# A change to a kernel

A Trainium2 kernel in raw Bass. Each change is traced through the code before it is run; then its result is given, and at the end why.

## The inputs

From the reference program:

~~~python
D_MODEL = 1024
BATCH = 1
SEQ = 256
DEPTH = 1
CHUNK = 64
DN_HEADS = 8
DN_HEAD_DIM = 64
DN_WIDTH = DN_HEADS * DN_HEAD_DIM
CONV_WIDTH = 4
POOL_GROUPS = 4
POOL_WINDOWS = (2, 4, 8, 16)
POOL_WIDTH = D_MODEL // 2
POOL_GROUP_DIM = POOL_WIDTH // POOL_GROUPS
N_BRANCH = 2
IN_WIDTH = 3 * DN_WIDTH + DN_WIDTH + 2 * DN_HEADS + POOL_WIDTH + N_BRANCH * D_MODEL
N_EXPERTS = 32
TOP_K = 4
D_FF = D_MODEL
SWIGLU_LIMIT = 7.0
SWIGLU_ALPHA = 1.702
NORM_EPS = 1e-6
kernel_name = "hybrid_deltanet_pool_moe_block"
_drawn_inputs = setup_inputs
def setup_inputs(seed: int = 0) -> dict:
    key = jax.random.key(seed)
    ks = jax.random.split(key, 24)
    f32 = jnp.float32
    nrm = lambda k, shape, s: jax.random.normal(k, shape, f32) * s
    dt = jnp.exp(jax.random.uniform(ks[4], (DEPTH, DN_HEADS), f32,
                                    math.log(1e-3), math.log(1e-1)))
    return {
        "x": jax.random.normal(ks[0], (BATCH, SEQ, D_MODEL), f32),
        "g_mix": 1.0 + nrm(ks[1], (DEPTH, D_MODEL), 0.02),
        "w_in": nrm(ks[2], (DEPTH, D_MODEL, IN_WIDTH), D_MODEL ** -0.5),
        "conv_w": nrm(ks[3], (DEPTH, CONV_WIDTH, 3 * DN_WIDTH), CONV_WIDTH ** -0.5),
        "a_log": jnp.log(jax.random.uniform(ks[5], (DEPTH, DN_HEADS), f32, 1.0, 16.0)),
        "dt_bias": dt + jnp.log(-jnp.expm1(-dt)),
        "dn_norm": 1.0 + nrm(ks[6], (DEPTH, DN_HEAD_DIM), 0.02),
        "w_up_a": nrm(ks[7], (DEPTH, DN_WIDTH, D_MODEL), DN_WIDTH ** -0.5),
        "pool_w": nrm(ks[8], (DEPTH, POOL_GROUPS, POOL_GROUP_DIM, POOL_GROUP_DIM), POOL_GROUP_DIM ** -0.5),
        "pool_scale": 1.0 + nrm(ks[9], (DEPTH, POOL_WIDTH), 0.02),
        "w_up_b": nrm(ks[10], (DEPTH, POOL_WIDTH, D_MODEL), POOL_WIDTH ** -0.5),
        "w_out": nrm(ks[11], (DEPTH, D_MODEL, D_MODEL), D_MODEL ** -0.5),
        "g_ffn": 1.0 + nrm(ks[12], (DEPTH, D_MODEL), 0.02),
        "w_router": nrm(ks[13], (DEPTH, D_MODEL, N_EXPERTS), D_MODEL ** -0.5),
        "b_router": nrm(ks[14], (DEPTH, N_EXPERTS), 0.01),
        "w_gate_up": nrm(ks[15], (DEPTH, N_EXPERTS, D_MODEL, 2 * D_FF), D_MODEL ** -0.5),
        "b_gate_up": nrm(ks[16], (DEPTH, N_EXPERTS, 2 * D_FF), 0.01),
        "w_down": nrm(ks[17], (DEPTH, N_EXPERTS, D_FF, D_MODEL), D_FF ** -0.5),
        "b_down": nrm(ks[18], (DEPTH, N_EXPERTS, D_MODEL), 0.01),
        "g_final": 1.0 + nrm(ks[19], (D_MODEL,), 0.02),
    }
def setup_inputs(seed=0):
    import zlib
    import numpy as np
    out = dict(_drawn_inputs(seed))
    spreads = {}
    factors = {'dn_norm': 2.827,
     'b_gate_up': 8.0,
     'b_down': 24.017,
     'g_final': 23.0,
     'pool_scale': 3.717,
     'b_router': 3.071}
    for name, (base, spread) in spreads.items():
        noise = np.random.default_rng([zlib.crc32(name.encode()), seed]).standard_normal(out[name].shape)
        drawn = base * np.exp(spread * noise) if base else spread * noise
        out[name] = __import__('jax').numpy.asarray(drawn.astype(out[name].dtype))
    for name, factor in factors.items():
        out[name] = (out[name] * factor).astype(out[name].dtype)
    return out
~~~

## The kernel

This version passes the check below. Parts that the changes do not touch are left out, as marked.

~~~python
from contextlib import ExitStack
import concourse.bass as bass
import numpy as np
from concourse import mybir
F32 = mybir.dt.float32
F32R = mybir.dt.float32r
I32 = mybir.dt.int32
ALU = mybir.AluOpType
ACT = mybir.ActivationFunctionType
AX = mybir.AxisListType
P = 128
D = 1024
L = 256
TT = L // P
KD = D // P
HEADS, HD = 8, 64
HP = HEADS // 2
C = 64
NCH = L // C
SLOTS = HP * NCH
HALF = SLOTS // 2
DN = HEADS * HD
TAPS = 4
POOLS = (2, 4, 8, 16)
UPAD = 16
E = 32
TOP_K = 4
F = D
LIMIT, ALPHA = 7.0, 1.702
EPS = 1e-6
CAP = 64
ROUNDS = L // CAP
UNIT = 2 * D
GU_UNITS = KD
WD_UNITS = F // P // 2
UNITS = GU_UNITS + WD_UNITS
RING = 16
BATCH = 4
GROUP = 4
assert GROUP * UNITS % RING == 0 and E % GROUP == 0
LEVELS = (2, 4, 8, 16, 32)
# ... lines 42 to 48 left out
NCONST = _at
# ... lines 50 to 54 left out
NPARAM = _at
MARK, GONE = -3.2e38, -3.3e38
# ... lines 57 to 62 left out
    def put(name, value):
        a, w = CONSTS[name]
        t[:, a:a + w] = value
# ... lines 66 to 87 left out
GROUPS = ([("k", K0), ("k", K0 + 256), ("q", Q0), ("q", Q0 + 256), ("v", V0), ("v", V0 + 256),
           ("u", U0), ("u", U0 + 256)] + [("gb", GB0 + 256 * i) for i in range(4)]
          + [("z", Z0), ("z", Z0 + 256)] + [("ga", GA0 + 256 * i) for i in range(4)])
W_SLOTS = 3
POOL_GROUPS = 8
WUSE = ([("in", g) for g in range(len(GROUPS))] + [("pool", 0), ("pool", 1)]
        + [("ub", i) for i in range(4)] + [("ua", i) for i in range(4)]
        + [("wo", i) for i in range(4)])
W_ON_DVE = ("ub", "ua", "wo")
def wuse(kind, i):
    n = WUSE.index((kind, i))
    dve = kind in W_ON_DVE
    return n, sum((k in W_ON_DVE) == dve for k, _ in WUSE[:n + 1])
JOBS = ([(n, h) for n in ("KT", "VT", "KK", "KQ", "AT") for h in (0, 1)]
# ... lines 102 to 108 left out
JOB = {j: n for n, j in enumerate(JOBS)}
# ... lines 110 to 112 left out
    order = []
    def jobs(*names):
        order.extend(("job",) + n for n in names)
    def filler(count=1):
        order.extend(b for b in [next(blocks, None) for _ in range(count)] if b)
# ... lines 118 to 151 left out
ORDER = schedule()
def on_act(job):
    return job[0][0:2] in ("KT", "VT", "AT", "TN", "NT", "WT", "U", "O")
def act_number(job):
    return sum(on_act(j) for j in JOBS[:JOB[job] + 1])
def build_program(nc, x, consts, params, w_in, pool_w, w_up_a, w_up_b, w_out, w_router,
                  w_gate_up, b_gate_up, w_down, b_down, g_final, out):
    with ExitStack() as ctx:
        below = GU_UNITS * UNIT
        with nc.sbuf_tensor("below_rounded", [P, below], F32):
            with nc.sbuf_tensor("rounded", [P, WD_UNITS * UNIT + (2 + 4 + 8) * D], F32R) as rounded:
                pass
        place, used = {}, [-below]
        def sb(name, shape, dt=F32):
            place[name] = used[0]
            used[0] += -(-int(np.prod(shape[1:])) // 8) * 8
            return ctx.enter_context(nc.sbuf_tensor(name, shape, dt))
        def rounded_at(name, first, size):
            return rounded[:, place[name] + first:place[name] + first + size]
        def sem(name):
            return ctx.enter_context(nc.semaphore(name))
        ps = ctx.enter_context(nc.psum_tensor("ps", [P, 8, 512], F32))
        ring = sb("ring", [P, UNITS, UNIT])
        hT = sb("hT", [P, KD, L])
        wring = sb("wring", [P, 2, KD, 256])
# ... lines 177 to 190 left out
        CP = 4 + L
# ... lines 192 to 196 left out
        def slots(at):
            return scr[:, at:at + SLOTS * C].rearrange("p (s n) -> p s n", s=SLOTS)
        Kb, kd, vtok, F1, F2, A, qkT, egr = (slots(o + i * SLOTS * C) for i in range(8))
        o += 8 * SLOTS * C
        LT = [slots(o), slots(0)]
        AT, N = slots(SLOTS * C), slots(2 * SLOTS * C)
        T, ktok = (wout[:, i].rearrange("p (s n) -> p s n", s=SLOTS) for i in range(2))
        def k_rows(a):
            return a.rearrange("p (k n) -> p k n", k=KD)
        wslot = [wring[:, 0], wring[:, 1], k_rows(ring[:, GU_UNITS + 1, :])]
        w_hi = [k_rows(rounded_at("wout", i * D, 2 * D)) for i in (2, 4)]
        w_lo = [k_rows(rounded_at(name, first, 2 * D)) for name, first in (
            ("wring", 0), ("wring", 2 * D), ("ring", (GU_UNITS + 1) * UNIT))]
        hT_hi, hT_lo = k_rows(rounded_at("hT", 0, 2 * D)), k_rows(rounded_at("ring", GU_UNITS * UNIT, 2 * D))
        h_full = k_rows(ring[:, GU_UNITS + 2, :])
        poolw = wout[:, 6, 0:4 * P].rearrange("p (g n) -> p g n", g=4)
        w_ba = k_rows(wout[:, 6, 4 * P:5 * P])
        ba_lo, ba_hi = (k_rows(rounded_at("wout", 6 * D + i * P, P)) for i in (4, 5))
        WT, U = A, AT
        xn = cq.rearrange("p b n -> p (b n)")[:, 0:TT * D].rearrange("p (t n) -> p t n", t=TT)
        sq = TTm.rearrange("p s n -> p (s n)").rearrange("p (b n) -> p b n", b=HP)
        sg = zT[:, 0:2, :]
        zsig = F1.rearrange("p s n -> p (s n)").rearrange("p (b n) -> p b n", b=HP)
        usum = F2.rearrange("p s n -> p (s n)")[:, 0:3 * (UPAD + L)].rearrange("p (g n) -> p g n", g=3)
        gtri = ub.rearrange("p a b n -> p (a b n)")[:, 0:TT * HEADS * P].rearrange(
            "p (t h n) -> p t h n", t=TT, h=HEADS)
        oT = kT
        S, Sg, vnew = state[:, 0], state[:, 1], state[:, 2]
        upa = wring.rearrange("p s k n -> p (s k n)").rearrange("p (k n) -> p k n", k=4)
        upb = ring[:, GU_UNITS + 2:GU_UNITS + 4, :].rearrange("p u n -> p (u n)").rearrange(
            "p (k n) -> p k n", k=4)
        late_slots = wout.rearrange("p (u a) n -> p u (a n)", a=UNIT // D)
        def unit_slot(u):
            s = u % RING
            return ring[:, s, :] if s < UNITS else late_slots[:, s - UNITS, :]
        zx = ub.rearrange("p a b n -> p (a b n)")
        xn2 = zx[:, 0:2048].rearrange("p (t n) -> p t n", t=TT)
        xe = mo[:, 0:512].rearrange("p (k n) -> p k n", k=KD)
        gmin, sig, act_t, act_a, actT, outS = (mo[:, 512 + 512 * i:1024 + 512 * i] for i in range(6))
        ctS = mo[:, 3584:3840]
        selw = mo[:, 3840:4096].rearrange("p (t n) -> p t n", t=TT)
        sel = mo[:, 4096:4224].rearrange("p (t n) -> p t n", t=TT)
        NPOS = ROUNDS * E + 1
        pos = mo[:, 4224:4224 + TT * NPOS].rearrange("p (t n) -> p t n", t=TT)
        comb = mo[:, 4552:4552 + TT * NPOS].rearrange("p (t n) -> p t n", t=TT)
        combT = mo[0:E, 4864:4864 + L]
        rt = mo[:, 5120:6144]
        h2T = hT
        xrows = hT[:, 0:2].rearrange("p k n -> p (k n)")
        wf = wring.rearrange("p s k n -> p (s k n)")
        b_gu = wf[0:1, 0:2 * F]
        b_dn = wf[0:E, 2 * F:3 * F]
        gfin = wf[:, 3 * F:4 * F]
        def cc(name):
            a, w = CONSTS[name]
            return cst[:, a:a + w]
        def pp(name):
            a, w = PARAMS[name]
            return par[:, a:a + w]
        ident, ones, ones_blk, tri, eye = cc("ident"), cc("ones"), cc("ones_blk"), cc("tri"), cc("eye")
        head_sum, head_row = cc("head_sum"), cc("head_row")
        inv_rows = sm[0:HEADS, 256:512]
        ssx, rstd = sm[:, 0:2], sm[:, 2:4]
        half_ss = sm[:, 6:8]
        eps_c = sm[:, 5:6]
        av, ab, sp_, gtok, beta_t = (sm[:, 16 + 16 * i:32 + 16 * i].rearrange("p (t h) -> p t h", t=TT)
                                     for i in range(5))
        ea = sm[:, 96:104]
        colG, colB, colL, eG, bEG, kdf, egl = (sm[:, 112 + 16 * i:128 + 16 * i] for i in range(7))
        x_landed = [sem(f"x_landed{t}") for t in range(TT)]
        tables_landed = sem("tables_landed")
        small_landed = sem("small_landed")
        w_landed = [sem(f"w_landed{s}") for s in range(W_SLOTS)]
        upa_landed, upb_landed, wout_landed = sem("upa_landed"), sem("upb_landed"), sem("wout_landed")
        late_landed = sem("late_landed")
        out_landed = sem("out_landed")
        pads_zeroed = sem("pads_zeroed")
        ss_ready, var_sqrt, rstd_ready = sem("ss_ready"), sem("var_sqrt"), sem("rstd_ready")
        h_hi_ready, h_split = sem("h_hi_ready"), sem("h_split")
        w_hi_ready, w_lo_pool, w_lo_dve = sem("w_hi_ready"), sem("w_lo_pool"), sem("w_lo_dve")
        ba_hi_ready, ba_split = sem("ba_hi_ready"), sem("ba_split")
        xn_ready, xT_done, hT_ready = sem("xn_ready"), sem("xT_done"), sem("hT_ready")
        w_done, w_act, w_dve = sem("w_done"), sem("w_act"), sem("w_dve")
        conv_ready, sig_ready, silu_ready = sem("conv_ready"), sem("sig_ready"), sem("silu_ready")
        sq_ready, sumsq_done, norm_sqrt, normed = (sem("sq_ready"), sem("sumsq_done"),
                                                   sem("norm_sqrt"), sem("normed"))
        ba_done, ba_read, sp_exp, decay_act = sem("ba_done"), sem("ba_read"), sem("sp_exp"), sem("decay_act")
        g_ready, cols_done, cols_ready, cols_exp, cols_all = (sem("g_ready"), sem("cols_done"),
                                                              sem("cols_ready"), sem("cols_exp"), sem("cols_all"))
        rows_done, rows_exp, rows_diff, f_exp, f_ready = (sem("rows_done"), sem("rows_exp"),
                                                          sem("rows_diff"), sem("f_exp"), sem("f_ready"))
        dn_pe, dn_dve, dn_act = sem("dn_pe"), sem("dn_dve"), sem("dn_act")
        tok_scaled, base_ready, lt_ready = sem("tok_scaled"), sem("base_ready"), sem("lt_ready")
        qg_ready, s_ready = sem("qg_ready"), sem("s_ready")
        z_ready, pooled_ready, pool_step = sem("z_ready"), sem("pooled_ready"), sem("pool_step")
        inv_ready, norms_spread, o_ready = sem("inv_ready"), sem("norms_spread"), sem("o_ready")
        mix_ready, x1_ready, xn2_ready = sem("mix_ready"), sem("x1_ready"), sem("xn2_ready")
        x2T_done, h2T_ready, logits_done = sem("x2T_done"), sem("h2T_ready"), sem("logits_done")
        soft_in, soft_exp, mask_ready, count_done, route_ready = (
            sem("soft_in"), sem("soft_exp"), sem("mask_ready"), sem("count_done"), sem("route_ready"))
        combT_done, combT_ready, zero_ready = sem("combT_done"), sem("combT_ready"), sem("zero_ready")
        flag_ready = sem("flag_ready")
        dve_step = sem("dve_step")
        act_step = sem("act_step")
        unit_landed = [sem(f"unit_landed{s}") for s in range(RING)]
        bias_landed = sem("bias_landed")
        unit_used, bias_used = sem("unit_used"), sem("bias_used")
        sel_ready, selw_ready, gathered, xe_ready = sem("sel_ready"), sem("selw_ready"), sem("gathered"), sem("xe_ready")
        gmin_ready, gate_sig, gu_read, act_ready = sem("gmin_ready"), sem("gate_sig"), sem("gu_read"), sem("act_ready")
        ct_done, ct_copied, actT_done, actT_copied = sem("ct_done"), sem("ct_copied"), sem("actT_done"), sem("actT_copied")
        out_copied, scattered = sem("out_copied"), sem("scattered")
        up_ready, rows_copied, turned = sem("up_ready"), sem("rows_copied"), sem("turned")
        y_ready, ssf_ready, f_sqrt, fin_ready = sem("y_ready"), sem("ssf_ready"), sem("f_sqrt"), sem("fin_ready")
        def bank_q(job):
            r = JOB[job] % 3
            return [ps[0:C, 2 + 2 * r, :], ps[C:P, 3 + 2 * r, :]]
        def after_job(eng, job):
            eng.wait_ge(dn_dve, JOB[job] + 1)
            if on_act(job):
                eng.wait_ge(dn_act, act_number(job))
        def flat_banks(first, n):
            return ps[:, first:first + 2, :].rearrange("p b m -> p (b m)").rearrange(
                "p (s n) -> p s n", n=n)
        def hslots(a, h):
            return a[:, h * HALF:(h + 1) * HALF, :]
        def bc(a, n):
            return a.unsqueeze(2).to_broadcast([a.shape[0], a.shape[1], n])
        def rep(a, m):
            return a.unsqueeze(1).to_broadcast([a.shape[0], m, a.shape[1]])
        def chunk(a, n):
            return a.rearrange("p (hp n) c -> p hp n c", hp=HP)[:, :, n, :]
        def low_part(eng, g, ready):
            for b in range(2):
                eng.wait_ge(w_hi_ready, 2 * g + b + 1)
                c = slice(b * P, (b + 1) * P)
                eng.tensor_tensor(w_lo[g % W_SLOTS][:, :, c], wslot[g % W_SLOTS][:, :, c],
                                  w_hi[g % 2][:, :, c].bitcast(F32), ALU.subtract).then_inc(ready, 1)
        block = ctx.enter_context(nc.Block())
        @block.sync
        def _(sp):
            for t in range(TT):
                sp.dma_start(xs[:, t], x[t * P:(t + 1) * P, :]).then_inc(x_landed[t], 16)
            sp.dma_start(cst[:], consts).then_inc(tables_landed, 16)
            sp.dma_start(par[:], params).then_inc(tables_landed, 16)
            w_rows = w_in.rearrange("(k p) n -> p k n", p=P)
            def load_group(g):
                if g >= W_SLOTS:
                    sp.wait_ge(w_done, wuse("in", g - W_SLOTS)[0] + 1)
                col = GROUPS[g][1]
                sp.dma_start(wslot[g % W_SLOTS], w_rows[:, :, col:col + 256]).then_inc(
                    w_landed[g % W_SLOTS], 16)
            load_group(0)
            sp.dma_start(w_ba, w_rows[:, :, BA0:BA0 + 2 * HEADS]).then_inc(small_landed, 16)
            load_group(1)
            sp.dma_start(poolw, pool_w.rearrange("g c d -> c g d")).then_inc(small_landed, 16)
            sp.dma_start(wrt[:], w_router.rearrange("(k p) e -> p k e", p=P)).then_inc(small_landed, 16)
            for g in range(2, len(GROUPS)):
                load_group(g)
                if g == 7:
                    sp.wait_ge(h_split, 4)
                    sp.dma_start(upb, w_up_b.rearrange("(k p) n -> p k n", p=P)).then_inc(upb_landed, 16)
            def load_unit(e, u, slot):
                if u < GU_UNITS:
                    ins = sp.dma_start(unit_slot(slot), w_gate_up[bass.ds(e, 1), u * P:(u + 1) * P, :].rearrange(
                        "a p n -> p (a n)"))
                else:
                    k = 2 * (u - GU_UNITS)
                    ins = sp.dma_start(
                        unit_slot(slot).rearrange("p (k n) -> p k n", k=2),
                        w_down[bass.ds(e, 1), k * P:(k + 2) * P, :].rearrange("a (k p) n -> p (a k) n", p=P))
                ins.then_inc(unit_landed[slot % RING], 16)
            def load_bias(e):
                sp.dma_start(b_gu, b_gate_up[bass.ds(e, 1), :]).then_inc(bias_landed, 16)
            sp.wait_ge(w_done, wuse("pool", 1)[0] + 1)
            for a in (0, 4):
                sp.dma_start(wout[:, a:a + 4], w_out.rearrange("(k p) n -> p k n", p=P)[
                    :, a:a + 4, :]).then_inc(wout_landed, 16)
            sp.dma_start(upa, w_up_a.rearrange("(k p) n -> p k n", p=P)).then_inc(upa_landed, 16)
            sp.wait_ge(o_ready, HP)
            for u in range(GU_UNITS):
                load_unit(0, u, u)
            sp.wait_ge(w_done, wuse("ua", 3)[0] + 1)
            load_bias(0)
            sp.dma_start(b_dn, b_down).then_inc(late_landed, 16)
            sp.dma_start(gfin, g_final.to_broadcast([P, D])).then_inc(late_landed, 16)
            for u in range(GU_UNITS, UNITS):
                load_unit(0, u, u)
            sp.wait_ge(w_done, wuse("wo", 3)[0] + 1)
            for u in range(RING - UNITS):
                load_unit(1, u, UNITS + u)
            def load_expert(g, m, e, first=0):
                for u in range(first, UNITS):
                    n = UNITS * m + u
                    if u == RING - UNITS:
                        sp.wait_ge(bias_used, GROUP * g + m)
                        load_bias(e)
                    sp.wait_ge(unit_used, GROUP * UNITS * g + n - RING + 1)
                    load_unit(e, u, n)
            load_expert(0, 1, 1, RING - UNITS)
            for m in range(2, GROUP):
                load_expert(0, m, m)
            with sp.Fori(1, E // GROUP) as g:
                for m in range(GROUP):
                    load_expert(g, m, GROUP * g + m)
            sp.wait_ge(flag_ready, 2)
            over = sp.value_load(flag[0:1, 0:1], min_val=0, max_val=L)
            with sp.If(over > CAP):
                with sp.Fori(1, ROUNDS) as r:
                    with sp.Fori(0, E // GROUP) as g:
                        for m in range(GROUP):
                            load_expert(r * (E // GROUP) + g, m, GROUP * g + m)
                sp.nop()
            for t in range(TT):
                sp.wait_ge(fin_ready, t + 1)
                sp.dma_start(out[t * P:(t + 1) * P, :], xn2[:, t]).then_inc(out_landed, 16)
            sp.wait_ge(out_landed, 16 * TT)
        @block.tensor
        def _(pe):
            def bank_free(kind, i):
                n = wuse(kind, i)[0]
                if n >= 2:
                    k2, i2 = WUSE[n - 2]
                    pe.wait_ge(w_dve if k2 in W_ON_DVE else w_act, wuse(k2, i2)[1])
                return n % 2
            def project(g, b):
                bank = bank_free("in", g)
                o_ = ps[:, bank, b * L:(b + 1) * L]
                hi, lo = w_hi[g % 2][:, :, b * P:(b + 1) * P], w_lo[g % W_SLOTS][:, :, b * P:(b + 1) * P]
                pe.wait_ge(w_hi_ready, 2 * g + b + 1)
                for k in range(KD):
                    pe.matmul(o_, hi[:, k], hT_hi[:, k, :], start=k == 0, stop=False)
                if g < POOL_GROUPS:
                    pe.wait_ge(w_lo_pool, 2 * g + b + 1)
                else:
                    pe.wait_ge(w_lo_dve, 2 * (g - POOL_GROUPS) + b + 1)
                for k in range(KD):
                    pe.matmul(o_, lo[:, k], hT_hi[:, k, :], start=False, stop=False)
                if (g, b) == (0, 0):
                    pe.wait_ge(h_split, 4)
                for k in range(KD):
                    mm = pe.matmul(o_, hi[:, k], hT_lo[:, k, :], start=False, stop=k == KD - 1)
                if b == 1:
                    mm.then_inc(w_done, 1)
            def job(name, h):
                j = JOB[(name, h)]
                if j >= 3:
                    after_job(pe, JOBS[j - 3])
                banks = bank_q((name, h))
                level = name.lstrip("MTN")
                if name in ("WS", "O", "DS"):
                    n = h
                    if name == "WS":
                        pe.wait_ge(s_ready, n)
                    if name == "DS" or name == "O":
                        if n == 0:
                            after_job(pe, ("U", 0))
                            after_job(pe, ("U", 1))
                        else:
                            after_job(pe, ("WS", n))
                    if name == "O" and n == 0:
                        pe.wait_ge(qg_ready, 1)
                    vn = chunk(U, 0) if n == 0 else vnew
                    for hp in range(HP):
                        for q in range(2):
                            r = slice(q * C, (q + 1) * C)
                            o_ = banks[q][:, hp * C:(hp + 1) * C]
                            if name == "WS":
                                mm = pe.matmul(o_, chunk(WT, n)[r, hp], S[r, hp], start=True, stop=True)
                            elif name == "DS":
                                mm = pe.matmul(o_, chunk(kd, n)[r, hp], vn[r, hp], start=True, stop=True)
                            else:
                                if n:
                                    pe.matmul(o_, S[r, hp], chunk(egr, n)[r, hp], start=True, stop=False)
                                mm = pe.matmul(o_, vn[r, hp], chunk(qkT, n)[r, hp], start=n == 0, stop=True)
                    mm.then_inc(dn_pe, 1)
                    return
                if (name, h) == ("KT", 0):
                    pe.wait_ge(normed, 2 * HP)
                    pe.wait_ge(rows_diff, 1)
                    pe.wait_ge(rows_exp, 1)
                if name == "VT":
                    pe.wait_ge(silu_ready, 6)
                if (name, h) == ("VT", 0):
                    pe.wait_ge(cols_ready, 1)
                if name == "KQ":
                    pe.wait_ge(normed, 2 * HP)
                if name == "AT":
                    after_job(pe, ("KK", h))
# ... lines 485 to 522 left out
            def group(g):
                project(g, 0)
                project(g, 1)
            def sums_of_squares(i):
                pe.wait_ge(sq_ready, i + 1)
                if i:
                    pe.wait_ge(norm_sqrt, i)
                for hp in range(HP):
                    mm = pe.matmul(ps[0:HEADS, 7, 0:L], head_sum[:, hp * HEADS:(hp + 1) * HEADS],
                                   sq[:, hp], start=hp == 0, stop=hp == HP - 1)
                mm.then_inc(sumsq_done, 1)
            def spread_norms(i):
                pe.wait_ge(inv_ready, i + 1)
                if i == 1:
                    pe.wait_ge(normed, HP)
                for hp in range(HP):
                    mm = pe.matmul(ps[:, (2, 2, 6)[i] + hp // 2, (hp % 2) * L:(hp % 2 + 1) * L],
                                   head_row[0:HEADS, hp * P:(hp + 1) * P], inv_rows, start=True, stop=True)
                mm.then_inc(norms_spread, 1)
# ... lines 542 to 578 left out
            def up_project(kind, i, w, v):
                bank = bank_free(kind, i)
                for b in range(2):
                    m = 2 * i + b
                    for k in range(4):
                        mm = pe.matmul(ps[:, bank, b * L:(b + 1) * L], w[:, k, m * P:(m + 1) * P],
                                       v[:, k], start=k == 0, stop=k == 3)
                mm.then_inc(w_done, 1)
            for what, *which in ORDER:
                if what == "job":
# ... lines 589 to 591 left out
                elif what == "pool":
# ... lines 593 to 595 left out
                    for g in (2 * i, 2 * i + 1):
                        mm = pe.matmul(ps[:, bank, (g % 2) * L:(g % 2 + 1) * L], poolw[:, g],
                                       ub[:, 0, g, UPAD:], start=True, stop=True)
                    mm.then_inc(w_done, 1)
                elif what == "ub":
                    if which[0] == 0:
                        pe.wait_ge(upb_landed, 16)
                        pe.wait_ge(w_act, wuse("pool", 1)[1])
                    up_project("ub", which[0], upb, ub[:, 1, :, UPAD:])
                elif what == "qsum":
# ... lines 606 to 617 left out
            def mix_out(i):
                t, c = i // 2, i % 2
                bank = bank_free("wo", i)
                for k in range(KD):
                    pe.wait_ge(mix_ready, k // 2 + 1)
                    mm = pe.matmul(ps[:, bank, :], gates[:, 0, k, t * P:(t + 1) * P],
                                   wout[:, k, c * 512:(c + 1) * 512], start=k == 0, stop=k == KD - 1)
                mm.then_inc(w_done, 1)
            def turn(t):
                pe.wait_ge(xn2_ready, t + 1)
                for k in range(KD):
                    mm = pe.transpose(ps[:, 2 + 2 * t + k // 4, (k % 4) * P:(k % 4 + 1) * P],
                                      xn2[:, t, k * P:(k + 1) * P], ident)
                    if k % 4 == 3:
                        mm.then_inc(x2T_done, 1)
            def route(t):
                for k in range(KD):
                    if k % 4 == 0:
                        pe.wait_ge(h2T_ready, 2 * t + k // 4 + 1)
                    mm = pe.matmul(ps[:, 6 + t, 0:E], h2T[:, k, t * P:(t + 1) * P], wrt[:, k],
                                   start=k == 0, stop=k == KD - 1)
                mm.then_inc(logits_done, 1)
# ... lines 640 to 657 left out
            def y(t, c):
                return ps[:, 4 + 2 * t + c, :]
            def gather(i, first=False):
                pe.wait_ge(sel_ready, i + 1)
                if first:
                    pe.wait_ge(flag_ready, 1)
                for t in range(TT):
                    for c in range(2):
                        mm = pe.matmul(ps[c * CAP:(c + 1) * CAP, 3, :], sel[:, t, :],
                                       xn2[:, t, c * 512:(c + 1) * 512], start=t == 0, stop=t == TT - 1)
                mm.then_inc(gathered, 1)
            def turn_gathered(i):
                pe.wait_ge(rows_copied, i + 1)
                for j in range(4):
                    mm = pe.transpose(ps[:, 3, j * P:(j + 1) * P], xrows[:, j * P:(j + 1) * P], ident)
                mm.then_inc(turned, 1)
            def scatter():
                for t in range(TT):
                    for c in range(2):
                        r = slice(c * CAP, (c + 1) * CAP)
                        mm = pe.matmul(y(t, c), ctS[r, t * P:(t + 1) * P], outS[r, :],
                                       start=False, stop=False, skip_group_check=True)
                    mm.then_inc(scattered, 1)
            def start_gate_up(i, chunks=range(4)):
                pe.wait_ge(bias_landed, 16 * (i + 1))
                for a in chunks:
                    r = slice((a % 2) * CAP, (a % 2 + 1) * CAP)
                    mm = pe.matmul(ps[r, a // 2, :], ones[0:1, 0:CAP], b_gu[:, a * 512:(a + 1) * 512],
                                   start=True, stop=False)
                if chunks[-1] == 3:
                    mm.then_inc(bias_used, 1)
            def start_y():
                pe.wait_ge(combT_ready, 1)
                pe.wait_ge(late_landed, 32)
                for t in range(TT):
                    for c in range(2):
                        mm = pe.matmul(y(t, c), combT[:, t * P:(t + 1) * P], b_dn[:, c * 512:(c + 1) * 512],
                                       start=True, stop=False, skip_group_check=True)
                    mm.then_inc(scattered, 1)
            def wait_units(g, n, k, batch):
                if k % batch == 0:
                    for m in range(n, n + batch):
                        pe.wait_ge(unit_landed[m % RING], 16 * (GROUP * UNITS // RING * g + m // RING + 1))
# ... lines 701 to 775 left out
        def _(dve):
            steps = [0]
            def step(ins):
                steps[0] += 1
                ins.then_inc(dve_step, 1)
                dve.wait_ge(dve_step, steps[0])
            def add_scaled(o_, a, s, b, o0=ALU.mult, o1=ALU.add):
                return dve.scalar_tensor_tensor(out=o_, in0=a, scalar=s, in1=b, op0=o0, op1=o1)
            dve.memset(eps_c, EPS).then_inc(zero_ready, 1)
            junk = zT.rearrange("p b n -> p (b n)")
            def square_sum(v, o_):
                return dve.tensor_tensor_reduce(out=junk[:, 0:v.shape[1]], in0=v, in1=v, scale=1.0, scalar=0.0,
                                                op0=ALU.mult, op1=ALU.add, accum_out=o_)
            def mean_square(t):
                step(square_sum(xs[:, t], ssx[:, t:t + 1]))
                dve.tensor_scalar(ssx[:, t:t + 1], ssx[:, t:t + 1], 1.0 / D, EPS, ALU.mult, ALU.add).then_inc(
                    ss_ready, 1)
            def scale_rows(n, t, o_, ready):
                dve.wait_ge(var_sqrt, n + 1)
                step(dve.reciprocal(rstd[:, t:t + 1], rstd[:, t:t + 1]))
                dve.tensor_scalar(o_[:, t], xs[:, t], rstd[:, t:t + 1], None, ALU.mult).then_inc(ready, 1)
# ... lines 797 to 818 left out
            def convolve(g):
                dve.wait_ge(w_act, g + 1)
                if g == 0:
                    dve.wait_ge(pads_zeroed, 1)
                for b in (2 * g, 2 * g + 1):
                    step(dve.tensor_scalar(cq[:, b], cpad[:, b, 1:1 + L], conv[:, b, 0:1], None, ALU.mult))
                    for j in range(1, TAPS):
                        ins = add_scaled(cq[:, b], cpad[:, b, 1 + j:1 + j + L], conv[:, b, j:j + 1], cq[:, b])
                        if j < TAPS - 1:
                            step(ins)
                    ins.then_inc(conv_ready, 1)
            def silu(g):
                dve.wait_ge(sig_ready, g + 1)
                dve.tensor_tensor(cq[:, 2 * g:2 * g + 2], cq[:, 2 * g:2 * g + 2], sg, ALU.mult).then_inc(
                    silu_ready, 1)
            def invert_norms(i):
                dve.wait_ge(norm_sqrt, i + 1)
                dve.reciprocal(inv_rows, inv_rows).then_inc(inv_ready, 1)
            def spread(i, hp):
                return ps[:, (2, 2, 6)[i] + hp // 2, (hp % 2) * L:(hp % 2 + 1) * L]
            def normalise(i):
                dve.wait_ge(norms_spread, i + 1)
                for hp in range(HP):
                    v = (kT, qT)[i][:, hp]
                    add_scaled(v, v, (1.0, HD ** -0.5)[i], spread(i, hp), ALU.mult, ALU.mult).then_inc(normed, 1)
# ... lines 844 to 919 left out
            def gated(kind, i):
                n, count = wuse(kind, i)
                dve.wait_ge(w_done, n + 1)
                side = 1 if kind == "ub" else 0
                if i == 0:
                    dve.wait_ge(w_act, wuse("in", len(GROUPS) - 1)[1])
                v = gates[:, side, 2 * i:2 * i + 2]
                dve.tensor_tensor(v, v, ps[:, n % 2, :].rearrange("p (b n) -> p b n", b=2),
                                  ALU.mult).then_inc(w_dve, 1)
            dve.wait_ge(f_ready, 2)
            for what, *which in ORDER:
# ... lines 931 to 936 left out
                elif (what, *which) == ("in", 14, 1):
                    dve.wait_ge(w_act, wuse("in", 13)[1])
                    dve.tensor_tensor(zT[:], zT[:], zsig, ALU.mult).then_inc(z_ready, 1)
                elif what == "qsum":
# ... lines 941 to 955 left out
            for i in range(4):
                gated("ua", i)
                dve.wait_ge(w_dve, wuse("ua", i)[1])
                dve.tensor_tensor(gates[:, 0, 2 * i:2 * i + 2], gates[:, 0, 2 * i:2 * i + 2],
                                  gates[:, 1, 2 * i:2 * i + 2], ALU.add).then_inc(mix_ready, 1)
            def add_mixer(i):
                t, c = i // 2, i % 2
                n, count = wuse("wo", i)
                dve.wait_ge(w_done, n + 1)
                v = xs[:, t, c * 512:(c + 1) * 512]
                dve.tensor_tensor(v, v, ps[:, n % 2, :], ALU.add).then_inc(w_dve, 1)
                dve.wait_ge(w_dve, count)
                step(square_sum(v, half_ss[:, c:c + 1]))
                if c == 1:
                    step(dve.tensor_tensor(ssx[:, t:t + 1], half_ss[:, 0:1], half_ss[:, 1:2], ALU.add))
                    dve.tensor_scalar(ssx[:, t:t + 1], ssx[:, t:t + 1], 1.0 / D, EPS, ALU.mult, ALU.add).then_inc(
                        ss_ready, 1)
            def empty_turned(t):
                for h in range(2):
                    dve.wait_ge(x2T_done, 2 * t + h + 1)
                    dve.tensor_tensor(
                        h2T[:, 4 * h:4 * h + 4, t * P:(t + 1) * P],
                        ps[:, 2 + 2 * t + h, :].rearrange("p (k n) -> p k n", k=4),
                        bc(pp("gffn")[:, 4 * h:4 * h + 4], P), ALU.mult).then_inc(h2T_ready, 1)
            add_mixer(0)
            add_mixer(1)
            scale_rows(2, 0, xn2, xn2_ready)
            add_mixer(2)
            empty_turned(0)
            add_mixer(3)
            scale_rows(3, 1, xn2, xn2_ready)
            empty_turned(1)
            logit = rt[:, 512:512 + TT * (E + 4)].rearrange("p (t e) -> p t e", t=TT)
            mask = rt[:, 64:128].rearrange("p (t e) -> p t e", t=TT)
            left = rt[:, 640:640 + TT * (E + 4)].rearrange("p (t e) -> p t e", t=TT)
            top = rt[:, 192:208].rearrange("p (t e) -> p t e", t=TT)
            soft = rt[:, 224:288].rearrange("p (t e) -> p t e", t=TT)
            den = rt[:, 288:290]
            where = rt[:, 320:384].rearrange("p (t e) -> p t e", t=TT)
            dve.memset(rt[:, 480:488], MARK)
            dve.memset(pos[:, :, NPOS - 1:NPOS], -1.0)
            dve.memset(comb[:, :, NPOS - 1:NPOS], 0.0)
            def build_sel(i):
                for t in range(TT):
                    ins = dve.tensor_scalar(sel[:, t], cc("iota")[:, 0:CAP], pos[:, t, bass.ds(i, 1)], None,
                                            ALU.is_equal)
                ins.then_inc(sel_ready, 1)
            def build_selw(i):
                for t in range(TT):
                    ins = dve.tensor_scalar(selw[:, t], cc("iota"), pos[:, t, bass.ds(i, 1)],
                                            comb[:, t, bass.ds(i, 1)], ALU.is_equal, ALU.mult)
                ins.then_inc(selw_ready, 1)
            for t in range(TT):
                dve.wait_ge(logits_done, t + 1)
                step(dve.tensor_tensor(logit[:, t, 0:E], ps[:, 6 + t, 0:E], pp("brouter"), ALU.add))
                step(dve.tensor_copy(logit[:, t, E:E + 4], rt[:, 480:484]))
                step(dve.max(out=top[:, t], in_=logit[:, t, 0:E]))
                dve.tensor_scalar(soft[:, t], logit[:, t, 0:E], top[:, t, 0:1], None, ALU.subtract).then_inc(soft_in, 1)
                step(dve.tensor_copy(top[:, t, TOP_K:8], rt[:, 484:488]))
                step(dve.match_replace(out=left[:, t], in_to_replace=top[:, t], in_values=logit[:, t],
                                       imm_value=GONE))
                ins = dve.tensor_tensor(mask[:, t], logit[:, t, 0:E], left[:, t, 0:E], ALU.is_gt)
                ins.then_inc(mask_ready, 1)
            dve.wait_ge(mask_ready, TT)
            dve.wait_ge(soft_exp, 1)
            step(dve.tensor_tensor(soft, soft, mask, ALU.mult))
            step(dve.tensor_reduce(den, soft, AX.X, ALU.add))
            step(dve.reciprocal(den, den))
            for t in range(TT):
                step(dve.tensor_scalar(comb[:, t, 0:ROUNDS * E].rearrange("p (r e) -> p r e", r=ROUNDS),
                                       rep(soft[:, t], ROUNDS), den[:, t:t + 1], None, ALU.mult))
            dve.wait_ge(count_done, 1)
            step(add_scaled(where, ps[:, 2, 0:TT * E].rearrange("p (t e) -> p t e", t=TT), 1.0, mask,
                            ALU.add, ALU.mult))
            for r in range(ROUNDS):
                ins = dve.tensor_scalar(pos[:, :, r * E:(r + 1) * E], where, -1.0 - r * CAP, None, ALU.add)
                if r == 0:
                    step(ins)
                    dve.wait_ge(count_done, 2)
                    dve.tensor_reduce(rt[0:1, 490:491], ps[0:1, 3, 0:E], AX.X, ALU.max).then_inc(flag_ready, 1)
                    build_sel(0)
            dve.wait_ge(flag_ready, 1)
            dve.tensor_copy(flag[0:1, 0:1], rt[0:1, 490:491]).then_inc(flag_ready, 1)
            build_selw(0)
            def empty_gather(i):
                dve.wait_ge(turned, i + 1)
                for c in range(2):
                    ins = dve.tensor_tensor(
                        xe[:, 4 * c:4 * c + 4, :],
                        ps[:, 3, :].rearrange("p (j c n) -> p j c n", j=4, c=2)[:, :, c, :],
                        bc(pp("gffn")[:, 4 * c:4 * c + 4], CAP), ALU.mult)
                ins.then_inc(xe_ready, 1)
            def expert(i, more=True):
                dve.wait_ge(gathered, i + 1)
                if more:
                    build_sel(i + 1)
                dve.wait_ge(unit_used, UNITS * i + GU_UNITS)
                dve.tensor_scalar(gmin, ps[:, 0, :], LIMIT, None, ALU.min).then_inc(gmin_ready, 1)
                dve.tensor_scalar(act_t, ps[:, 1, :], LIMIT, -LIMIT, ALU.min, ALU.max).then_inc(gu_read, 1)
                dve.wait_ge(gu_read, i + 1)
                add_scaled(act_t, act_t, 1.0, gmin, ALU.add, ALU.mult).then_inc(up_ready, 1)
                dve.wait_ge(up_ready, i + 1)
                dve.wait_ge(gate_sig, i + 1)
                dve.tensor_tensor(act_a, act_t, sig, ALU.mult).then_inc(act_ready, 1)
                if more:
                    dve.wait_ge(ct_done, i + 1)
                    build_selw(i + 1)
                    empty_gather(i + 1)
            def first_expert(i):
                build_sel(i)
                build_selw(i)
                empty_gather(i)
            empty_gather(0)
            with dve.Fori(0, E - 1) as i:
                expert(i)
            expert(E - 1, more=False)
            over = dve.value_load(flag[0:1, 0:1], min_val=0, max_val=L)
            with dve.If(over > CAP):
                dve.wait_ge(ct_done, E)
                first_expert(E)
                with dve.Fori(E, ROUNDS * E - 1) as i:
                    expert(i)
                expert(ROUNDS * E - 1, more=False)
                dve.wait_ge(scattered, TT * (ROUNDS * E + 1))
            for t in range(TT):
                dve.wait_ge(scattered, TT * E + t + 1)
                v = xs[:, t].rearrange("p (c n) -> p c n", c=2)
                dve.tensor_tensor(v, v, ps[:, 4 + 2 * t:6 + 2 * t, :], ALU.add).then_inc(y_ready, 1)
            for t in range(TT):
                dve.wait_ge(f_sqrt, t + 1)
                step(dve.reciprocal(rstd[:, t:t + 1], rstd[:, t:t + 1]))
                add_scaled(xn2[:, t], xs[:, t], rstd[:, t:t + 1], gfin, ALU.mult, ALU.mult).then_inc(fin_ready, 1)
        @block.scalar
        def _(act):
            fn = act.activation
            def copy(o_, i_):
                return act.copy(o_, i_)
            act.wait_ge(zero_ready, 1)
            def root(n, t):
                act.wait_ge(ss_ready, n + 1)
                fn(rstd[:, t:t + 1], ssx[:, t:t + 1], ACT.Sqrt).then_inc(var_sqrt, 1)
            root(0, 0)
            root(1, 1)
            def high_part(g):
                if g >= 2:
                    act.wait_ge(w_done, wuse("in", g - 2)[0] + 1)
                act.wait_ge(w_landed[g % W_SLOTS], 16 * (g // W_SLOTS + 1))
                for b in range(2):
                    c = slice(b * P, (b + 1) * P)
                    copy(w_hi[g % 2][:, :, c], wslot[g % W_SLOTS][:, :, c]).then_inc(w_hi_ready, 1)
            for t in range(TT):
                for h in range(2):
                    act.wait_ge(hT_ready, 2 * t + h + 1)
                    part = (slice(None), slice(4 * h, 4 * h + 4), slice(t * P, (t + 1) * P))
                    copy(hT_hi[part], h_full[part]).then_inc(h_hi_ready, 1)
            high_part(0)
            act.wait_ge(small_landed, 48)
            copy(ba_hi, w_ba).then_inc(ba_hi_ready, 1)
            high_part(1)
            def to_conv(g):
                act.wait_ge(w_done, g + 1)
                copy(cpad[:, 2 * g:2 * g + 2, 4:], ps[:, g % 2, :].rearrange("p (b n) -> p b n", b=2)).then_inc(
                    w_act, 1)
            def sigmoid(g):
                act.wait_ge(conv_ready, 2 * g + 2)
                act.wait_ge(silu_ready, g)
                fn(sg, cq[:, 2 * g:2 * g + 2], ACT.Sigmoid).then_inc(sig_ready, 1)
            def square(i):
                act.wait_ge(silu_ready, 2 * i + 2)
                if i:
                    act.wait_ge(sumsq_done, i)
                fn(sq, (kT, qT)[i], ACT.Square).then_inc(sq_ready, 1)
            def norm_root(i, scale=1.0):
                act.wait_ge(sumsq_done, i + 1)
                if i:
                    act.wait_ge(norms_spread, i)
                fn(inv_rows, ps[0:HEADS, 7, 0:L], ACT.Sqrt, bias=eps_c[0:HEADS], scale=scale).then_inc(norm_sqrt, 1)
            to_conv(0)
            high_part(2)
            act.wait_ge(ba_read, 1)
            act.wait_ge(tables_landed, 32)
            fn(ab, ab, ACT.Exp, scale=-1.0).then_inc(act_step, 1)
            fn(ea, pp("alog"), ACT.Exp)
            act.wait_ge(act_step, 1)
            fn(ab, ab, ACT.Ln, bias=1.0).then_inc(sp_exp, 1)
            fn(beta_t, ps[:, 6, 0:32].rearrange("p (t n) -> p t n", t=TT)[:, :, 0:HEADS],
               ACT.Sigmoid).then_inc(decay_act, 1)
            to_conv(1)
            high_part(3)
            sigmoid(0)
            sigmoid(1)
            square(0)
            to_conv(2)
            high_part(4)
            act.wait_ge(cols_ready, 2)
            fn(eG, colG, ACT.Exp)
            fn(kdf, kdf, ACT.Exp)
            fn(egl, colL, ACT.Exp).then_inc(cols_exp, 1)
            sigmoid(2)
            to_conv(3)
            high_part(5)
            sigmoid(3)
            norm_root(0)
            square(1)
            to_conv(4)
            high_part(6)
            act.wait_ge(rows_diff, 1)
            fn(egr, flat_banks(4, C), ACT.Exp).then_inc(rows_exp, 1)
            fn(F2, F2, ACT.Exp).then_inc(f_exp, 1)
            act.wait_ge(rows_diff, 2)
            fn(F1, F1, ACT.Exp, scale=-1.0).then_inc(f_exp, 1)
            sigmoid(4)
            to_conv(5)
            high_part(7)
            sigmoid(5)
            dest = {"KT": ktok, "VT": vtok, "AT": AT, "TN": T, "NT": TTm, "WT": WT, "U": U}
            for what, *which in ORDER:
                if what == "job" and on_act(tuple(which)):
                    name, h = which
                    act.wait_ge(dn_pe, JOB[(name, h)] + 1)
                    kind = name.rstrip("0123456789")
                    if kind == "WT" and h == 0:
                        act.wait_ge(lt_ready, 2 * len(LEVELS))
                    bank = bank_q((name, h))[1]
                    if kind == "O":
                        ins = copy(oT[C:P, :, h * C:(h + 1) * C],
                                   bank[:, 0:HP * C].rearrange("p (s n) -> p s n", n=C))
                    else:
                        ins = copy(dest[kind][C:P, h * HALF:(h + 1) * HALF],
                                   bank.rearrange("p (s n) -> p s n", n=C))
                    ins.then_inc(dn_act, 1)
                elif what == "in" and which[1] == 1:
                    g = which[0]
                    kind = GROUPS[g][0]
                    n = wuse("in", g)[0]
                    act.wait_ge(w_done, n + 1)
                    v = ps[:, n % 2, :].rearrange("p (b n) -> p b n", b=2)
                    at = 2 * sum(k == kind for k, _ in GROUPS[:g])
                    if kind == "u":
                        ins = copy(ub[:, 0, at:at + 2, UPAD:], v)
                    elif kind == "z":
                        copy(zT[:, at:at + 2], v)
                        after_job(act, ("KK", 1))
                        ins = fn(zsig[:, at:at + 2], v, ACT.Sigmoid)
                    else:
                        ins = fn(gates[:, 1 if kind == "gb" else 0, at:at + 2], v, ACT.Sigmoid)
                    ins.then_inc(w_act, 1)
                    if g + 2 < len(GROUPS):
                        high_part(g + 2)
                elif what == "pool":
                    i = which[0]
                    n = wuse("pool", i)[0]
                    act.wait_ge(w_done, n + 1)
                    if i == 0:
                        act.wait_ge(pooled_ready, 4)
                    for b in range(2):
                        g = 2 * i + b
                        ins = fn(ub[:, 1, g, UPAD:], ps[:, n % 2, b * L:(b + 1) * L], ACT.Copy,
                                 scale=pp("pscale")[:, g:g + 1])
                    ins.then_inc(w_act, 1)
                elif what == "osquare":
                    act.wait_ge(dn_dve, len(JOBS))
                    act.wait_ge(dn_act, act_number(("O", NCH - 1)))
                    fn(sq, oT, ACT.Square).then_inc(sq_ready, 1)
                elif what == "qsum":
                    norm_root(1)
                elif what == "osum":
                    norm_root(2, 1.0 / HD)
            root(2, 0)
            root(3, 1)
            soft = rt[:, 224:288].rearrange("p (t e) -> p t e", t=TT)
            act.wait_ge(soft_in, TT)
            fn(soft, soft, ACT.Exp).then_inc(soft_exp, 1)
            def copy_rows(i):
                act.wait_ge(gathered, i + 1)
                copy(xrows, ps[:, 3, :]).then_inc(rows_copied, 1)
            copy_rows(0)
            act.wait_ge(combT_done, 1)
            copy(combT, ps[0:E, 6, 128:128 + L]).then_inc(combT_ready, 1)
            def expert(i, more=True):
                act.wait_ge(gmin_ready, i + 1)
                fn(sig, gmin, ACT.Sigmoid, scale=ALPHA).then_inc(gate_sig, 1)
                act.wait_ge(ct_done, i + 1)
                act.wait_ge(scattered, TT * (i + 1))
                copy(ctS, ps[:, 2, 0:L]).then_inc(ct_copied, 1)
                if more:
                    copy_rows(i + 1)
                act.wait_ge(actT_done, i + 1)
                copy(actT, ps[:, 2, :]).then_inc(actT_copied, 1)
                act.wait_ge(unit_used, UNITS * (i + 1))
                copy(outS, ps[:, 3, :]).then_inc(out_copied, 1)
# ... lines 1247 to 1264 left out
        def _(pool):
            steps = [0]
            def step(ins):
                steps[0] += 1
                ins.then_inc(pool_step, 1)
                pool.wait_ge(pool_step, steps[0])
# ... lines 1271 to 1297 left out
            for n, b in enumerate(LEVELS):
# ... lines 1299 to 1302 left out
                if n != len(LEVELS) - 1:
                    continue
                pool.wait_ge(w_act, wuse("in", 7)[1])
                after_job(pool, ("KQ", 1))
                u, s2, W = ub[:, 0], ub[:, 1], UPAD + L
# ... lines 1308 to 1317 left out
INPUTS = ("x", "consts", "params", "w_in", "pool_w", "w_up_a", "w_up_b", "w_out", "w_router",
          "w_gate_up", "b_gate_up", "w_down", "b_down", "g_final")
def kernel(**inputs):
# ... lines 1321 to 1323 left out
    def rows(v):
        return np.broadcast_to(v.reshape(1, -1), (P, v.size))
# ... lines 1326 to 1342 left out
    for name in INPUTS:
        v = np.ascontiguousarray(arrays[name])
        launch[f"in_{name}"] = v
        args.append(nc.dram_tensor(f"in_{name}", v.shape, mybir.dt.from_np(v.dtype), kind="ExternalInput").ap())
    out = nc.dram_tensor("out", (L, D), F32, kind="ExternalOutput").ap()
# ... lines 1348 to 1351 left out
~~~

## The check

Each version is built for the chip and then run in the instruction-level simulator with its race detector on. The run must end, and the outputs must be finite and agree with the reference within bounds. A version can fail by a data race, a semaphore race, a deadlock, NaN or inf, wrong values, a read of memory that it has not written, or a refusal by the build. The simulator fills memory that was never written with NaN and refuses most reads of bytes that still belong to an earlier tile.

## Change 1, to the kernel above

~~~diff
--- before.py
+++ after.py
@@ -341,7 +341,7 @@
             w_rows = w_in.rearrange("(k p) n -> p k n", p=P)
             def load_group(g):
                 if g >= W_SLOTS:
-                    sp.wait_ge(w_done, wuse("in", g - W_SLOTS)[0] + 1)
+                    pass
                 col = GROUPS[g][1]
                 sp.dma_start(wslot[g % W_SLOTS], w_rows[:, :, col:col + 256]).then_inc(
                     w_landed[g % W_SLOTS], 16)
~~~

### Trace

1. The diff has one hunk. In `load_group` on the sync queue, `sp.wait_ge(w_done, wuse("in", g - W_SLOTS)[0] + 1)` becomes `pass` for g >= 3. It touches the semaphores `w_done` and `w_landed[g % 3]`, the buffers `wslot[g % 3]`, and their aliases `w_lo[g % 3]`. Shapes, PSUM banks and space are unchanged.

2. The loop by hand. `GROUPS` has 8 + 4 + 2 + 4 = 18 entries, and `wuse("in", g)[0]` is g because the "in" entries open `WUSE`.
- g = 0, 1, 2: slots 0, 1, 2, with no wait before or after the change.
- g = 3: slot 0, formerly after `w_done >= 1`.
- g = 9: slot 0, formerly after `w_done >= 7`.
- g = 17: slot 2, formerly after `w_done >= 15`.

Each slot takes six loads, so each `w_landed` ends at 96, matching `16 * (g // W_SLOTS + 1)` for g = 15 to 17.

3. What still holds the sync queue? Before `load_group(3)` it executes only `dma_start` lines: `xs`, `cst`, `par`, group 0, `w_ba`, group 1, `poolw`, `wrt`, group 2. None is preceded by a wait. Groups 3 to 7 follow without one. The first wait met is `sp.wait_ge(h_split, 4)`, after group 7 is issued. It concerns the split of h and comes too late for groups 3 to 7. The next, `sp.wait_ge(w_done, wuse("pool", 1)[0] + 1)`, stands after group 17.

4. Who uses slot 0 for group 0? `wslot[0]` is `wring[:, 0]`, 8 × 256 fp32, 8 KiB per partition. `w_lo[0]` is `rounded_at("wring", 0, 2 * D)`, which the `place` arithmetic sets on the same 2048 elements.
- The DMA of group 0 writes the slot.
- `high_part(0)` reads it: `copy(w_hi[g % 2][:, :, c], wslot[g % W_SLOTS][:, :, c])`.
- `low_part` reads the slot and writes `w_lo[0]` over it.
- `project(0, b)` reads `lo[:, k]`, and its last matmul does `mm.then_inc(w_done, 1)`.

The removed wait was the one printed line tying the load of group 3 to the end of this chain.

5. Are the DMAs of groups 0 and 3 ordered by sharing a queue? Both write all of `wring[:, 0]`. The Trainium skill, "DMA: Bandwidth & Descriptors", states that descriptors on one engine start in order but a later one may finish writing before an earlier one, and that only the completion semaphore orders two DMAs. The sync queue never waits on `w_landed[0]`. The two writes have no ordering on any schedule, and the conflict exists once group 3 is issued. Groups 1 and 4, 2 and 5, 3 and 6, 4 and 7 repeat it.

6. The semaphore side. Both loads do `.then_inc(w_landed[g % W_SLOTS], 16)`. The wait in `high_part(0)` is `act.wait_ge(w_landed[0], 16)`. Formerly group 3's increment could come only after `w_done >= 1`, which follows `w_hi_ready`, which follows this wait. Now groups 0, 3 and 6 all increment `w_landed[0]` with nothing between them and that wait. The same skill page warns that with two DMAs in flight on one semaphore, early completions of the later one can fill the count before the first has landed. The threshold 16 can therefore be met by different increments, which is a semaphore race present on every schedule.

7. Which comes first in time? The scalar queue reaches `high_part(0)` only after `zero_ready`, `root(0, 0)`, `root(1, 1)` and four copies behind `hT_ready` 1 to 4. Those need x landed, the norms, and the transposes. The sync queue needs none of that to issue groups 3 to 7. The second write into slot 0 is thus issued before any engine waits on `w_landed[0]`. The increment from group 3 arrives only as that DMA's data lands, so the memory conflict precedes both the increment and the ambiguous wait.

8. Deadlock? A wait is removed and no increment is. `w_done` keeps its increments, and `h_split` does not depend on the removed line. Every `w_landed` threshold up to 96 is reached, so the queues still drain.

9. Later symptoms. If the run continued, `high_part(0)` could copy columns of group 3 or 6 in place of group 0, and a later load could overwrite `w_lo` under the matmuls, giving wrong values. On a chip, a read before all of group 0's data landed would need the count filled by partial completions, which is possible but not certain. The callers of `low_part` and the body of `schedule` are left out, but the whole sync queue is printed and it holds the deciding lines.

10. Weighing. First is the unordered pair of DMA writes into `wring[:, 0]` from groups 0 and 3, certain and met at the issue of group 3. Second is the ambiguous wait on `w_landed[0]`, also certain but met later, though a detector that examines DMA writes only at completion could name it first. Wrong values come last. The forecast is a failure by data race on `wslot[0]`.

Verdict before the run: it fails with a data race (chance of passing: 2 in 100).

### Result

The version failed with a data race.

~~~text
RaceCondition: Single-core race (core 0)
WRITE(wring) without proper synchronization with prior op WRITE(wring) that updates w_landed0 to 16, but this WRITE only waited on w_landed0 >= 0. Both are SDMA packets (numbered per (queue, engine) ring, over the whole run, in the order their producers registered them): prior is packets on HWDGE queue of SP (qSPDynamicHW) engines 0,1,2,3,4,5,6,7,8,9,10,11,12,13,14,15 (#4 on engine 0); current is packets on HWDGE queue of SP (qSPDynamicHW) engines 0,1,2,3,4,5,6,7,8,9,10,11,12,13,14,15 (#10 on engine 0): same ring (engine 0), but no packet from #4 up to (not including) #10 carries DMB or WB, an [cut]
Prior Instruction I-56 :  SP DMACopy out=[dt.float32@wring_set:[[4096, 128], [256, 8], [1, 256]]] in=[dt.float32@in_w_in_set+512:[[4624, 128], [591872, 8], [1, 256]]] queue=qSPDynamicHW mode=Copy oob_is_err=True cce_op=AluOpType.bypass single_packet=False ant_dge_precooked=True  update:S[w_landed0]+=16
Current Instruction I-62 :  SP DMACopy out=[dt.float32@wring_set:[[4096, 128], [256, 8], [1, 256]]] in=[dt.float32@in_w_in_set+256:[[4624, 128], [591872, 8], [1, 256]]] queue=qSPDynamicHW mode=Copy oob_is_err=True cce_op=AluOpType.bypass single_packet=False ant_dge_precooked=True  update:S[w_landed0]+=16
~~~

## Trying a fix

Step 5 found this fault: I-56 is the load of group 0 and I-62 that of group 3, both into `wring`, with `w_landed0 >= 0` as the only wait. A repair must order each reload after the slot's last reader, the `lo` matmuls of `project(g - 3, 1)`.

~~~diff
--- before.py
+++ after.py
@@ -278,4 +278,5 @@
         xn_ready, xT_done, hT_ready = sem("xn_ready"), sem("xT_done"), sem("hT_ready")
         w_done, w_act, w_dve = sem("w_done"), sem("w_act"), sem("w_dve")
+        lo_read = sem("lo_read")
         conv_ready, sig_ready, silu_ready = sem("conv_ready"), sem("sig_ready"), sem("silu_ready")
         sq_ready, sumsq_done, norm_sqrt, normed = (sem("sq_ready"), sem("sumsq_done"),
@@ -342,5 +343,5 @@
             def load_group(g):
                 if g >= W_SLOTS:
-                    pass
+                    sp.wait_ge(lo_read, g - W_SLOTS + 1)
                 col = GROUPS[g][1]
                 sp.dma_start(wslot[g % W_SLOTS], w_rows[:, :, col:col + 256]).then_inc(
@@ -431,5 +432,7 @@
                     pe.wait_ge(w_lo_dve, 2 * (g - POOL_GROUPS) + b + 1)
                 for k in range(KD):
-                    pe.matmul(o_, lo[:, k], hT_hi[:, k, :], start=False, stop=False)
+                    mm = pe.matmul(o_, lo[:, k], hT_hi[:, k, :], start=False, stop=False)
+                if b == 1:
+                    mm.then_inc(lo_read, 1)
                 if (g, b) == (0, 0):
                     pe.wait_ge(h_split, 4)
~~~

The increment of `lo_read` follows the landed wait, `w_hi_ready`, the low part and its last read, so it closes both the write race and the `w_landed` race, while the load still does not wait for `w_done`. The count is g + 1 after group g, matching the threshold. The risks are one more semaphore and left-out code that relied on the eight later matmuls. Both look small, since the later waits on `w_done` remain. Chance of passing: 91 in 100.

The patched version passed the check.

The run confirms that a wait on the slot's last `lo` matmuls, through `lo_read`, closes the reported fault; the patched version was not run on a chip. The patch cures it and gives up issuing groups 3 to 7 ahead of those reads. The eight matmuls on `hT_lo` stay outside the wait; waiting on `w_done` there would include them. "As the only wait" misreads `w_landed0 >= 0`: no wait on that semaphore preceded the load.

## Why change 1 failed

The Trainium skill, "DMA: Bandwidth & Descriptors", gives the rule: a dependent DMA must be issued behind the earlier one's full completion count. Before the change, `w_done >= 1` stood ahead of group 3. That increment ends `project(0, 1)`, behind `w_hi_ready >= 2`, which `high_part(0)` raises only after `w_landed[0] >= 16`.

A chip would be harmed too (not run): nothing keeps group 3's columns out of the slot before `high_part(0)` copies it.

The trace in hindsight. Steps 3 and 5 decided it. Step 4 is false in one detail: `mm.then_inc(w_done, 1)` stands under `if b == 1`, so `project(0, 0)` does not increment `w_done`. Step 10's doubt is settled: the detector named the write pair before any semaphore race. The ambiguous wait of step 6 and the wrong values of step 9 were not shown by a run; in the patched version `lo_read` also puts each later increment of `w_landed` behind the wait that counted the earlier one. Step 8's "`h_split` does not depend on the removed line" rested on left-out lines, since the increments of `h_split` are not printed. Step 4 rested on the left-out callers of `low_part` and on the allocator placing `w_lo[0]` over the slot; the verdict needed neither, but the patch's choice of the `lo` matmuls as the slot's last readers rests on both.

To carry over. When a wait is removed ahead of a DMA that refills a ring slot, find the first trip that reuses a slot and look for any remaining chain from the earlier load's full completion count, and from the slot's last reader, to the new issue. Issuing both loads from one queue does not supply that chain.
